# A change to a kernel

A Trainium2 kernel in raw Bass. Each change is traced through the code before it is run; then its result is given, and at the end why.

## The inputs

From the reference program:

~~~python
D_MODEL = 1024
BATCH = 1
SEQ = 256
DEPTH = 2
D_FF = 2816
RET_HEADS = 4
RET_QK_DIM = 128
RET_V_DIM = 128
RET_CHUNK = 128
MLA_HEADS = 8
MLA_NOPE = 64
MLA_ROPE = 32
MLA_V = 64
Q_LORA = 256
KV_LORA = 128
Q_BLOCK = 128
ROPE_THETA = 10000.0
EPS = 1e-6
RET_Q_W = RET_HEADS * RET_QK_DIM
RET_V_W = RET_HEADS * RET_V_DIM
IN_SPLITS = [RET_Q_W, RET_Q_W, RET_V_W, RET_V_W, Q_LORA, KV_LORA, MLA_ROPE]
IN_WIDTH = sum(IN_SPLITS)
IN_OFFSETS = list(np.cumsum(IN_SPLITS)[:-1])
MIX_WIDTH = RET_HEADS * RET_V_DIM + MLA_HEADS * MLA_V
DEPTH_2 = 1
GRID_W = 64
ATTN_HEADS = 8
ATTN_KV_HEADS = 2
GQA_GROUP = ATTN_HEADS // ATTN_KV_HEADS
HEAD_DIM = 64
ROPE_AXIS_DIM = HEAD_DIM // 2
HGRN_HEADS = 4
HGRN_DK = 128
HGRN_DV = 128
HGRN_CHUNK = 32
HGRN_SCALE = HGRN_DK ** -0.5
N_GROUPS = 4
EXPERTS_PER_GROUP = 8
N_EXPERTS = N_GROUPS * EXPERTS_PER_GROUP
TOP_K = 2
D_EXPERT = 512
ATTN_Q_W = ATTN_HEADS * HEAD_DIM
ATTN_KV_W = ATTN_KV_HEADS * HEAD_DIM
HGRN_K_W = HGRN_HEADS * HGRN_DK
def setup_inputs(seed=0):
    out = dict(first_inputs(seed))
    for name, value in second_inputs(seed + 1).items():
        if name != "x":
            out[name + "_2"] = value
    return out
def setup_inputs(seed=0):
    import zlib
    import numpy as np
    out = dict(_drawn_inputs(seed))
    spreads = {}
    factors = {'ret_head_norm': 3.318,
     'q_lat_norm': 7.483,
     'kv_lat_norm': 6.282,
     'qn_nope': 5.081,
     'qn_rope': 8.0,
     'kn_nope': 8.0,
     'kn_rope': 8.0,
     'g_mix_2': 3.902,
     'q_norm_2': 8.0,
     'k_norm_2': 8.0,
     'hgrn_norm_2': 18.97,
     'lb_fwd_2': 3.49,
     'lb_bwd_2': 3.903,
     'b_router_group_2': 30.456,
     'b_router_expert_2': 64.0,
     'g_ffn_2': 8.0,
     'w_router_group_2': 3.465,
     'w_router_expert_2': 3.402,
     'w_exp_gate_2': 3.228,
     'w_exp_up_2': 3.019,
     'w_exp_down_2': 3.013}
    for name, (base, spread) in spreads.items():
        noise = np.random.default_rng([zlib.crc32(name.encode()), seed]).standard_normal(out[name].shape)
        drawn = base * np.exp(spread * noise) if base else spread * noise
        out[name] = __import__('jax').numpy.asarray(drawn.astype(out[name].dtype))
    for name, factor in factors.items():
        out[name] = (out[name] * factor).astype(out[name].dtype)
    return out
~~~

## The kernel

This version passes the check below. Parts that the changes do not touch are left out, as marked.

~~~python
import math
from contextlib import ExitStack
import numpy as np
import concourse.bass as bass
from concourse import mybir
ACT = mybir.ActivationFunctionType
ALU = mybir.AluOpType
F32 = mybir.dt.float32
F32R = mybir.dt.float32r
I32 = mybir.dt.int32
AX = mybir.AxisListType.X
P = 128
D = 1024
S = 256
T = S // P
KC = D // P
# ... lines 17 to 26 left out
MH, NOPE, ROPE = 8, 64, 32
# ... lines 28 to 31 left out
AH, AKV, AD = 8, 2, 64
GH, GD, GC = 4, 128, 32
# ... lines 34 to 37 left out
NG, EG, NE, FE = 4, 8, 32, 512
BS = 32
Q = P // BS
MAXB = 2 * S // BS + NE
FK = FE // P
LOGITS = NG + NE
# ... lines 44 to 46 left out
def constants():
# ... lines 48 to 59 left out
    same = np.arange(P)[:, None] // GC == np.arange(P)[None, :] // GC
# ... lines 61 to 68 left out
    before = np.triu(np.ones((P, P)), 1)
    square = np.concatenate([before, np.ones((P, P))], axis=1).astype(np.float32)
    return {"route": np.ascontiguousarray(route), "square": square, "axial": np.ascontiguousarray(axial.astype(np.float32)), "reach": reach, "carry": np.ascontiguousarray(carry),
            "ident": np.eye(P, dtype=np.float32), "decay": decay.astype(np.float32),
# ... lines 73 to 75 left out
def program(nc, a, out, stages):
    with ExitStack() as ctx:
# ... lines 78 to 83 left out
        def at(name, shape, kb, dt=F32):
            return nc.alloc_sbuf_tensor_at(name, shape, dt, offset=base + int(kb * KB))
# ... lines 86 to 88 left out
        x = at("x", [P, T, D], 96)
        xn = at("xn", [P, T, D], 104)
        hboth = at("hboth", [P, KC, 2, S], 112, F32R)
        hhi, hlo = hboth[:, :, 0, :], hboth[:, :, 1, :]
        gain = at("gain", [P, D], 108)
# ... lines 94 to 96 left out
        gcols = at("gcols", [P, len(NORMS), KC], 207)
# ... lines 98 to 168 left out
        ident = at("ident", [P, P], 192)
# ... lines 170 to 184 left out
        expert_gu = [at(f"expert_gu{e}", [P, KC, Q, 2 * P], kb) for e, kb in enumerate((0, 48, 144))]
        expert_dn = [at(f"expert_dn{e}", [P, FK, D], kb + 32) for e, kb in enumerate((0, 48, 144))]
        kept_gu = [at(f"kept_gu{n}", [P, w, Q, 2 * P], kb) for n, (w, kb) in enumerate([(2, 128), (2, 136), (2, 96), (2, 112)])]
        hcol = at("hcol", [P, KC, S], 112)
        sink = at("sink", [P, D], 194.75)
        logits = at("logits", [P, T, LOGITS], 120)
        pick = at("pick", [P, T, 2, NE], 120.5)
        both = at("both", [P, T, NE], 122)
        place = at("place", [P, T, 2, NE], 122.25)
        e8 = at("e8", [P, T, NE], 122.75)
        g4 = at("g4", [P, T, 6, NG], 123)
        x8 = at("x8", [P, T, 6, EG], 123.25)
        blocks = at("blocks", [P, 3, NE], 123.75)
        fcum = at("fcum", [P, NE + 1], 125)
        cum = at("cum", [P, NE + 1], 124.25, I32)
        one = at("one", [P, T, 12], 124.5)
        diag = at("diag", [P, 8, P], 194.75)
        y_sb = at("y_sb", [P, D // Q], 206)
        h_e = at("h_e", [P, KC, BS], 121)
        e_th = at("e_th", [P, FE // Q], 202.25)
        e_sg = at("e_sg", [P, FE // Q], 202.75)
        e_hid = at("e_hid", [P, FE // Q], 126)
        e_hidT = at("e_hidT", [P, FK, BS], 126.5)
        take = at("take", [P, T, BS], 125.75)
        logitsT = at("logitsT", [P, S], 127)
        hits = at("hits", [P, 2 * T, BS], 125.25)
        w_router = at("w_router", [P, KC, LOGITS], 200)
        b_router = at("b_router", [P, LOGITS], 201.25)
        route = at("route", [P, 2 * NE + 2 * (MAXB + 1) + S // BS - 1], 192.5)
        square = at("square", [P, 2 * P], 193.5)
        rows4 = at("rows4", [P, 4, S], 194.75)
        give = at("give", [P, S], 198.75)
        give2 = at("give2", [P, S], 127)
        rel = at("rel", [P, 2 * T, MAXB + 1], 201.4375)
        pos_i = at("pos_i", [P, T], 205, I32)
        ang = at("ang", [P, T, NF], 142)
        turns = at("turns", [P, T, NF], 143)
        freq = at("freq", [P, NF], 144)
        sums = at("sums", [P, 2, MH, T], 205.25)
        bank = [ctx.enter_context(nc.psum_tensor(f"bank{i}", [P, 512], F32)) for i in range(8)]
        Y = bank[0:4]
        G_, U_ = bank[4:8:2], bank[5:8:2]
        TR = [bank[6], bank[7], bank[4], bank[5]]
        raw_landed = [[sem(f"raw_landed{p}{j}") for j in range(3)] for p in range(2)]
        hi_ready = sem("hi_ready")
        lo_ready = sem("lo_ready")
        split_used = sem("split_used")
        x_loaded = sem("x_loaded")
        consts_loaded = sem("consts_loaded")
# ... lines 234 to 257 left out
        x_ready = sem("x_ready")
        squares_ready = sem("squares_ready")
        xn_ready = sem("xn_ready")
# ... lines 261 to 343 left out
        logits_done = sem("logits_done")
        logits_copied = sem("logits_copied")
        expin_ready = sem("expin_ready")
        expout_ready = sem("expout_ready")
# ... lines 348 to 361 left out
        gathered = sem("gathered")
        he_ready = sem("he_ready")
# ... lines 364 to 392 left out
        def turned(i):
            return KC * i
# ... lines 395 to 471 left out
        def _(sp):
            sp.dma_start(ident[:], a["ident"]).then_inc(x_loaded, 16)
# ... lines 474 to 479 left out
            def ffn_batch(i, par, cols, wait):
                _, l, n = plan[i][0]
                wg, wu, wd = (a[f"ffn{n}_w_{w}"] for w in ("gate", "up", "down"))
                for j in range(3):
# ... lines 484 to 488 left out
                    else:
                        src = wd[l, bass.ds(cols * 2 * P, 2 * P), :].rearrange("(h p) n -> p h n", p=P)
                        dst = raw[:, par, j, :].rearrange("p (h n) -> p h n", n=D)
# ... lines 492 to 520 left out
            def gate_up(e, j, used):
                src = a["exp_gu"][bass.ds(e, 1), :, :].rearrange("e p n -> p (e n)")
                dst = expert_gu[j][:].rearrange("p k q n -> p (k q n)")
                n = KC * Q * P
# ... lines 525 to 532 left out
            if moe:
# ... lines 534 to 546 left out
                def kept_part(n, done):
                    c = slice(n * 4 * Q * P, (n + 1) * 4 * Q * P)
                    sp.dma_start(kept_gu[n][:].rearrange("p k q n -> p (k q n)"), a["exp_gu"][KEPT, :, c]).then_inc(done, 16)
                def gate_up_part(e, j, k0, k1, done):
                    c = slice(k0 * 2 * Q * P, k1 * 2 * Q * P)
# ... lines 552 to 583 left out
                sp.wait_ge(logits_done, 2)
                kept_part(3, kept_rest_landed)
                sp.wait_ge(squares_ready, 2 * (last + 1) + 2)
                sp.wait_ge(xn_ready, T)
                sp.wait_ge(logits_done, 4)
# ... lines 589 to 599 left out
            for t in range(T):
                for h in range(2):
                    if not moe:
                        sp.wait_ge(x_ready, 4 * len(stages) - 2 * (T - 1 - t))
                    elif h == 0:
                        sp.wait_ge(x_ready, 4 * len(plan) + t + 1)
                    else:
                        sp.wait_ge(xn_ready, 2 * T + t + 1)
                    sp.dma_start(out[0, t * P:(t + 1) * P, h * 512:(h + 1) * 512],
                                 (xn if moe else x)[:, t, h * 512:(h + 1) * 512]).then_inc(stored, 16)
            sp.wait_ge(stored, 32 * T)
        @block.gpsimd
        def _(gp):
# ... lines 613 to 624 left out
            for i, (st, b, m) in enumerate(plan):
                if st[0] == "mix2":
                    gp.wait_ge(x_ready, 4 * (i - 1))
# ... lines 628 to 646 left out
                if st[0] == "mid":
                    if last_mid is not None:
                        gp.wait_ge(x_ready, 4 * last_mid + 4)
# ... lines 650 to 689 left out
            if moe:
                gp.wait_ge(msc_ready, MH * kinds("mid") + 8)
                for dst, src in [
                    (w_router[:], a["router"]),
# ... lines 694 to 699 left out
                gp.dma_start(gain[:], a["g_ffn_2"][0:1, :].broadcast_to([P, D])).then_inc(tables_loaded, 16)
                rsqrt(T, nr[:, 0, :])
        @block.scalar
        def _(act):
            def split_hi(st, par, value, job, half, m, slot, inc=1):
# ... lines 705 to 708 left out
                nc.scalar.activation(slot_view(whi, slot, src), src, ACT.Copy).then_inc(hi_ready, inc)
            def norm_columns(i):
                if i == 0:
                    act.wait_ge(rest_loaded, 32)
                for k in range(KC):
# ... lines 714 to 716 left out
            def norm_square(i, t):
                act.wait_ge(x_ready, 4 * i + 2 * t - 2) if i else act.wait_ge(rest_loaded if t else x_loaded, 32)
                nc.scalar.activation(xn[:, t, :], x[:, t, :], ACT.Square,
                                     accum_out=small[:, 0, t:t + 1]).then_inc(squares_ready, 1)
            def row_scale(i):
                act.wait_ge(rcol_made, rcol_index(i) + 1)
                nc.scalar.activation(rcol[:], bank[7 if plan[i][0][0] == "mix2" else 0][:, 0:S], ACT.Copy).then_inc(rcol_ready, 1)
# ... lines 724 to 727 left out
            def ffn(i):
# ... lines 729 to 733 left out
                def window(c, o, r, last=False):
                    k = o // 2
                    act.wait_ge(split_used, OPEN + m - 4 + 3 * c)
                    nc.scalar.activation(gate_b[:, o % 2, :], G_[o % 2][:, S:2 * S], ACT.Copy).then_inc(lows_copied, 1)
# ... lines 738 to 740 left out
                    nc.scalar.activation(up_b[:, o % 2, :], U_[o % 2][:, S:2 * S], ACT.Copy).then_inc(lows_copied, 1)
                    act.wait_ge(actf_ready, base + c + 1)
                    nc.scalar.activation(act_hi[:, o % 2, :], act_f[:, o % 2, :], ACT.Copy).then_inc(acthi_ready, 1)
# ... lines 744 to 768 left out
            def mixer(i):
# ... lines 770 to 774 left out
                def turned_heads(o, t):
                    if o:
                        act.wait_ge(gkq_ready, 2 * z + 2)
                    for hh in range(2):
# ... lines 779 to 783 left out
                        else:
                            ins = nc.scalar.activation(dst, src, ACT.Copy)
                        ins.then_inc(mT_ready, 1)
                def turned_rows(o):
                    for t in range(T):
                        act.wait_ge(rtr_ready, 4 * z + 2 * o + t + 1)
                        nc.scalar.activation(qkT[o][:, :, t * P:(t + 1) * P],
                                             bank[(0, 1)[o] + 2 * t][:].rearrange("p (h c) -> p h c", c=P),
                                             ACT.Copy).then_inc(qkT_ready, 1)
# ... lines 793 to 801 left out
                def turned_weights(j):
                    for g in range(2):
                        act.wait_ge(ptr_ready, 8 * z + 2 * j + g + 1)
                        nc.scalar.activation(probT[j % 2][:, g, :], bank[(4, 6)[j % 2] + g][:, 0:3 * P], ACT.Copy).then_inc(pT_ready, 1)
                def high(j):
                    act.wait_ge(pv_ready, 4 * z + j + 1)
                    nc.scalar.activation(ymhi[:, j, :], bank[(4, 6)[j % 2]][:, 0:S], ACT.Copy).then_inc(ymhi_ready, 1)
# ... lines 809 to 816 left out
                for t in range(T):
                    act.wait_ge(lattr_ready, 2 * z + t + 1)
                    nc.scalar.activation(lat_hi[:, :, t * P:(t + 1) * P],
                                         bank[4 + t][:, 0:LAT].rearrange("p (k c) -> p k c", c=P),
                                         ACT.Copy).then_inc(lathi_ready, 1)
                splits(13)
                product(5)
                for t in range(T):
                    for h in range(2):
                        nc.scalar.activation(q[:, t, h * LAT:(h + 1) * LAT], bank[1 - t + 2 * h][:, 0:LAT], ACT.Copy).then_inc(q_ready, 1)
# ... lines 827 to 837 left out
                for t in range(T):
                    for h in range(2):
                        nc.scalar.activation(vm[:, t, h * S:(h + 1) * S].rearrange("p (h d) -> p h d", d=NOPE),
                                             bank[4 + 2 * t + h][:].rearrange("p (h d) -> p h d", d=P)[:, :, NOPE:P],
                                             ACT.Copy).then_inc(vm_ready, 1)
# ... lines 843 to 880 left out
                for t in range(T):
                    act.wait_ge(yrt_ready, 2 * z + t + 1)
                    nc.scalar.activation(hhi[:, 0:4, t * P:(t + 1) * P], bank[5 + 2 * t][:].rearrange("p (k c) -> p k c", c=P),
                                         ACT.Copy).then_inc(yrhi_ready, 1)
                splits(35)
            def mixer2(i):
# ... lines 887 to 916 left out
                def state_rows(d):
                    for t in range(T):
                        act.wait_ge(kst_ready, 2 * d + t + 1)
                        nc.scalar.activation(g_ksr[:, t, :], bank[2 + t][:], ACT.Copy).then_inc(ksr_ready, 1)
# ... lines 921 to 934 left out
                def turned_weights(j):
                    act.wait_ge(ptr_ready, 8 * kinds("mid") + 2 * j + 1)
                    nc.scalar.activation(a_pT[j][:, 0, :], bank[2 + 2 * (j % 2)][:], ACT.Copy).then_inc(apTa_ready, 1)
                def high(g, k0, k1, cols, src):
                    act.wait_ge(yt_ready, g + 1)
                    nc.scalar.activation(hhi[:, k0:k1, cols], src[:].rearrange("p (k c) -> p k c", k=k1 - k0), ACT.Copy).then_inc(yhi_ready, 1)
# ... lines 941 to 994 left out
                for g in range(3):
                    act.wait_ge(atr_ready, g + 1)
                    if g == 0:
                        nc.scalar.activation(aT_k[:], bank[2][:, 0:S], ACT.Copy).then_inc(aT_ready, 1)
                        nc.scalar.activation(aT_q[:, 0, :], bank[2][:, S:2 * S], ACT.Copy).then_inc(aT_ready, 1)
                    else:
                        nj = 2 if g == 1 else 1
                        nc.scalar.activation(aT_q[:, 2 * g - 1:2 * g - 1 + nj, :],
                                             bank[2 + g][:, 0:nj * S].rearrange("p (j c) -> p j c", c=S),
                                             ACT.Copy).then_inc(aT_ready, 1)
# ... lines 1005 to 1022 left out
                weights(3)
                splits(46)
                turned_weights(2)
                splits(47)
                turned_weights(3)
                splits(48)
                for g in range(2):
                    high(2 + g, 2 * g, 2 * g + 2, slice(0, S), bank[2 + g])
                splits(50)
                for c in range(2):
                    for t in range(T):
                        high(4 + 2 * c + t, 4 - 4 * c, 8 - 4 * c, slice(t * P, (t + 1) * P), bank[4 + 2 * c + t])
                    splits((53, 59)[c])
            def experts(i):
                n = turned(i)
                for t in range(T):
                    act.wait_ge(x_ready, 4 * i + 2 * t - 2)
                    if t:
                        act.wait_ge(squares_ready, 2 * i + 1)
                    nc.scalar.activation(sink[:], x[:, t, :], ACT.Square, accum_out=small[:, 0, t:t + 1]).then_inc(squares_ready, 1)
                    for h in range(2 if t == 0 else 1):
# ... lines 1044 to 1051 stand in the diff
                    nc.scalar.activation(xn[:, t, :], xn[:, t, :], ACT.Identity, scale=nr[:, 0, t:t + 1]).then_inc(xn_ready, 1)
                act.wait_ge(expin_ready, 1)
                nc.scalar.activation(g4[:, :, 1, :], g4[:, :, 0, :], ACT.Exp).then_inc(expout_ready, 1)
                act.wait_ge(expin_ready, 2)
                nc.scalar.activation(x8[:, :, 1, 0:1], x8[:, :, 0, 0:1], ACT.Exp).then_inc(expout_ready, 1)
                act.wait_ge(picks_ready, 2)
                for v_ in range(2):
                    for t in range(T):
                        ins = nc.scalar.activation(diag[:, 2 * (2 + v_) + t, :], ident[:], ACT.Identity, scale=one[:, t, 10 + v_:11 + v_])
                ins.then_inc(expout_ready, 1)
                for o in range(2):
                    act.wait_ge(rows_done, o + 1)
                    nc.scalar.activation(rows4[:, 2 - 2 * o:4 - 2 * o, :].rearrange("p v c -> p (v c)"), bank[7][:],
                                         ACT.Copy).then_inc(rows_ready, 1)
                act.wait_ge(cum_ready, 1)
                total = act.value_load(cum[0:1, NE:NE + 1], min_val=NE, max_val=MAXB)
                with act.Fori(0, total) as k:
                    act.wait_ge(gu_done, k + 1)
                    nc.scalar.activation(e_th[:], bank[4][:, 0:P], ACT.Tanh, scale=0.5).then_inc(eth_ready, 1)
                    act.wait_ge(ydown_done, k + 1)
                    nc.scalar.activation(y_sb[:], bank[5][:, 0:D // Q], ACT.Copy).then_inc(y_copied, 1)
                for t in range(T):
                    act.wait_ge(y_ready, ends_of(i) + 2 * t + 2)
                    nc.scalar.activation(xn[:, t, 512:1024], Y[2 * t + 1][:], ACT.Copy).then_inc(xn_ready, 1)
# ... lines 1076 to 1096 left out
        def _(dve):
# ... lines 1098 to 1134 left out
            def norm_columns(i):
                if i == 0:
                    dve.wait_ge(rest_loaded, 32)
                for k in range(KC):
# ... lines 1139 to 1142 left out
            def norm_mean(i):
                dve.wait_ge(squares_ready, 2 * i + 2)
                root([mean_eps(0, T, D)])
# ... lines 1146 to 1162 left out
            def update_row(i, scale, t):
                for h in range(2):
                    result(i, t, h)
                    by = nr[:, scale, t:t + 1] if isinstance(scale, int) else scale
                    nc.vector.scalar_tensor_tensor(x[:, t, h * 512:(h + 1) * 512], Y[2 * t + h][:], by,
                                                   x[:, t, h * 512:(h + 1) * 512],
                                                   ALU.mult, ALU.add).then_inc(x_ready, 1)
# ... lines 1170 to 1398 left out
            def mixer2(i):
# ... lines 1400 to 1634 left out
                nc.vector.tensor_tensor(w_router[:], w_router[:], gcols[:, i + 1, :].rearrange("p (k o) -> p k o", o=1).broadcast_to([P, KC, LOGITS]),
# ... lines 1636 to 1638 left out
                for t in range(T):
                    update_row(i, 0.5, t)
                    if t == 0:
                        dve.wait_ge(x_ready, 4 * i + 2)
                        nc.vector.tensor_tensor(xn[:, 0, :], x[:, 0, :], gain[:], ALU.mult).then_inc(xn_ready, 1)
            def experts(i):
                low = route[:, 0:NE]
                c = NE
                first_slot = route[:, c:c + MAXB + 1]
                c += MAXB + 1
                slot_of = route[:, c:c + MAXB + 1]
                c += MAXB + 1
                c += S // BS - 1
                ROUNDER = 1.5 * 2.0 ** 23
                iota = route[:, c:c + NE]
                V = nc.vector
                def value(j, t=slice(0, T)):
                    return one[:, t, j:j + 1]
                def first_of(hit, tmp, width, o):
                    ids = low[:, 0:width].rearrange("p (o w) -> p o w", o=1).broadcast_to([P, T, width])
                    link(V.tensor_tensor(tmp, hit, ids, ALU.mult))
                    link(V.tensor_reduce(value(o), tmp, AX, ALU.min))
                    link(V.tensor_tensor(hit, ids, value(o).broadcast_to([P, T, width]), ALU.is_equal))
                n = turned(i)
                dve.wait_ge(tr_ready, n + 4)
# ... lines 1664 to 1673 stand in the diff
                                              ALU.mult, ALU.add) for t in range(T)])
                V.memset(blocks[:, 2, :], ROUNDER)
                V.memset(fcum[:, 0:1], 0.0)
                V.memset(cum[:, 0:1].bitcast(F32), 0.0)
                def groups(w):
                    return w.rearrange("p t (g e) -> p t g e", g=NG)
                gl = logits[:, :, 0:NG]
                ge, gh, gt = (g4[:, :, o, :] for o in (1, 2, 3))
                link(V.tensor_reduce(value(0), gl, AX, ALU.max))
                V.tensor_tensor(g4[:, :, 0, :], gl, value(0).broadcast_to([P, T, NG]), ALU.subtract).then_inc(expin_ready, 1)
                link(V.tensor_tensor(gh, gl, value(0).broadcast_to([P, T, NG]), ALU.is_equal))
                first_of(gh, gt, NG, 3)
                in_group = gh.rearrange("p t (g o) -> p t g o", o=1).broadcast_to([P, T, NG, EG])
                link(V.tensor_tensor(groups(e8[:]), groups(logits[:, :, NG:]), in_group, ALU.mult))
                xs, h1, h2, tm = (x8[:, :, o, :] for o in (5, 2, 3, 4))
                link(V.tensor_reduce(xs, e8[:].rearrange("p t (g e) -> p t e g", g=NG), AX, ALU.add))
                link(V.tensor_reduce(value(4), xs, AX, ALU.max))
                link(V.tensor_tensor(h1, xs, value(4).broadcast_to([P, T, EG]), ALU.is_equal))
                first_of(h1, tm, EG, 6)
                link(V.scalar_tensor_tensor(tm, h1, -1e30, xs, ALU.mult, ALU.add))
                link(V.tensor_reduce(value(7), tm, AX, ALU.max))
                V.tensor_tensor(x8[:, :, 0, 0:1], value(7), value(4), ALU.subtract).then_inc(expin_ready, 1)
                link(V.tensor_tensor(h2, tm, value(7).broadcast_to([P, T, EG]), ALU.is_equal))
                first_of(h2, tm, EG, 8)
                link(*[V.tensor_tensor(groups(pick[:, :, e, :]), in_group,
                                       x8[:, :, 2 + e, :].rearrange("p t (o e) -> p t o e", o=1).broadcast_to([P, T, NG, EG]), ALU.mult)
                       for e in range(2)])
                V.tensor_tensor(both[:], pick[:, :, 0, :], pick[:, :, 1, :], ALU.add).then_inc(picks_ready, 1)
                dve.wait_ge(expout_ready, 1)
                link(V.tensor_reduce(value(1), ge, AX, ALU.add))
                dve.wait_ge(expout_ready, 2)
                second = x8[:, :, 1, 0:1]
                link(V.scalar_tensor_tensor(value(9), second, 1.0, value(1), ALU.add, ALU.mult))
                link(V.reciprocal(value(9), value(9)))
                V.tensor_scalar(value(10), value(9), 0.5, None, ALU.mult)
                V.scalar_tensor_tensor(value(11), second, 0.5, value(9), ALU.mult, ALU.mult).then_inc(picks_ready, 1)
                dve.wait_ge(counts_done, 1)
                before_me = bank[5][:, 0:T * NE].rearrange("p (t n) -> p t n", t=T)
                V.tensor_tensor(hits[:, 0:T, :], iota.rearrange("p (o s) -> p o s", o=1).broadcast_to([P, T, BS]),
                                before_me[:, :, 0:1].broadcast_to([P, T, BS]), ALU.is_equal).then_inc(take_step, 1)
                dve.wait_ge(take_step, 1)
                V.tensor_tensor(take[:], hits[:, 0:T, :], both[:, :, 0:1].broadcast_to([P, T, BS]), ALU.mult).then_inc(take_ready, 1)
                dve.wait_ge(counts_done, 2)
                link(V.tensor_scalar(blocks[:, 0, :], bank[7][:, 0:NE], 1.0, (BS - 1) / 2, ALU.max, ALU.add))
# ... lines 1718 to 1723 stand in the diff
                link(V.tensor_tensor(place[:], pick[:], e8[:].rearrange("p t (o n) -> p t o n", o=1).broadcast_to([P, T, 2, NE]), ALU.mult))
                link(V.tensor_reduce(one[:, :, 2:4], place[:], AX, ALU.add))
                link(V.tensor_tensor(rel[:].rearrange("p (t e) m -> p t e m", e=2),
                                     one[:, :, 2:4].rearrange("p t (e o) -> p t e o", o=1).broadcast_to([P, T, 2, MAXB + 1]),
                                     first_slot.rearrange("p (a o m) -> p a o m", a=1, o=1).broadcast_to([P, T, 2, MAXB + 1]), ALU.subtract))
                def tokens_to_slots(kk, value_):
                    V.tensor_tensor(hits[:], iota.rearrange("p (o s) -> p o s", o=1).broadcast_to([P, 2 * T, BS]),
                                    rel[:, :, kk].broadcast_to([P, 2 * T, BS]), ALU.is_equal).then_inc(take_step, 1)
# ... lines 1732 to 1741 stand in the diff
                ins.then_inc(diag_ready, 1)
                dve.wait_ge(rows_ready, 2)
                total = dve.value_load(cum[0:1, NE:NE + 1], min_val=NE, max_val=MAXB)
                with dve.Fori(0, total) as k:
                    tokens_to_slots(bass.ds(k + 1, 1), k + 2)
                    dve.wait_ge(eth_ready, k + 1)
                    V.scalar_tensor_tensor(e_sg[:], e_th[:], 1.0, bank[4][:, 0:P], ALU.add, ALU.mult).then_inc(block_step, 1)
                    dve.wait_ge(block_step, k * 3 + 1)
                    V.tensor_tensor(e_hid[:], e_sg[:], bank[4][:, P:2 * P], ALU.mult).then_inc(block_step, 1)
                    dve.wait_ge(block_step, k * 3 + 2)
                    V.transpose(e_hidT[:].rearrange("p k s -> p (k s)"), e_hid[:]).then_inc(ehid_ready, 1)
                    slots_to_columns(k + 2)
                    dve.wait_ge(given, k + 1)
                    V.scalar_tensor_tensor(give[:], rows4[:, 0, :], slot_of[:, bass.ds(k, 1)], rows4[:, 2, :], ALU.is_equal, ALU.mult)
                    V.scalar_tensor_tensor(give2[:], rows4[:, 1, :], slot_of[:, bass.ds(k, 1)], rows4[:, 3, :],
                                           ALU.is_equal, ALU.mult).then_inc(block_step, 1)
                    dve.wait_ge(block_step, k * 3 + 3)
                    V.tensor_tensor(give[:], give[:], give2[:], ALU.add).then_inc(give_ready, 1)
                for t in range(T):
                    dve.wait_ge(y_ready, ends_of(i) + 2 * t + 1)
                    V.tensor_copy(xn[:, t, 0:512], Y[2 * t][:]).then_inc(x_ready, 1)
# ... lines 1763 to 1799 left out
        def _(pe):
# ... lines 1801 to 1807 left out
            def norm_columns(i):
                for g in range(2):
                    for t in range(T):
                        if i:
                            pe.wait_ge(x_ready, 4 * (i - 1) + 2 * t + g + 1)
                        elif t:
                            pe.wait_ge(rest_loaded, 32)
                        for k in range(4 * g, 4 * g + 4):
                            ins = nc.tensor.transpose(turned_bank(i, k)[:, (k % 2) * S + t * P:(k % 2) * S + (t + 1) * P],
                                                      x[:, t, k * P:(k + 1) * P], ident[:])
                            if t == T - 1:
                                ins.then_inc(tr_ready, 1)
            def row_scale(i):
                pe.wait_ge(rb_ready, T * rcol_index(i) + T)
                for t in range(T):
                    ins = nc.tensor.matmul(bank[7 if plan[i][0][0] == "mix2" else 0][:, t * P:(t + 1) * P], rb[:, t, :], ident[:],
                                           start=True, stop=True)
                ins.then_inc(rcol_made, 1)
            def ffn(i):
# ... lines 1827 to 1832 left out
                def low_products(out_, wl, mm, used):
                    pe.wait_ge(lo_ready, mm + 1)
                    for k in range(KC):
                        ins = nc.tensor.matmul(out_[:, 0:S], wl[:, k, :], hhi[:, k, :], start=False, stop=k == KC - 1,
                                               skip_group_check=True)
                    ins.then_inc(split_used, used)
                def gate_up(o, mg, mu, sg_, su_, scale=False):
                    for e, (mm, slot) in enumerate([(mg, sg_), (mu, su_)]):
# ... lines 1841 to 1845 left out
                        for k in range(KC):
                            high_product(out_, wh, k)
                        low_products(out_, wl, mm, 1)
                def first_gate_up(mg, mu):
                    gate, up = ((G_[0], *parts(mg), mg, 1), (U_[0], *parts(mu), mu, 2))
                    for both in ([(gate,), (up,)] if i == 0 else [(gate, up)]):
                        for _, _, _, mm, _ in both:
                            pe.wait_ge(hi_ready, mm + 1)
                        for k in range(KC):
# ... lines 1855 to 1885 left out
            def mixer(i):
# ... lines 1887 to 1908 left out
                def turn_rows(o):
                    for t in range(T):
                        for h in range(RH):
                            ins = nc.tensor.transpose(bank[(0, 1)[o] + 2 * t][:, h * P:(h + 1) * P], rows[:, o, t, h * P:(h + 1) * P], ident[:])
                        ins.then_inc(rtr_ready, 1)
                def turn_heads(o, t):
                    for hh in range(2):
                        for h in range(4):
                            ins = nc.tensor.transpose(bank[(4, 6)[t] + hh][0:QD, h * P:(h + 1) * P],
                                                      (q, kf)[o][:, t, (4 * hh + h) * QD:(4 * hh + h + 1) * QD], ident[:])
# ... lines 1919 to 1931 left out
                def turn_weights(j):
                    for g in range(2):
                        pe.wait_ge(share_ready, 8 * z + 2 * j + g + 1)
                        for o in range(3):
                            ins = nc.tensor.transpose(bank[(4, 6)[j % 2] + g][:, o * P:(o + 1) * P],
                                                      prob[j % 2][:, g, o * P:(o + 1) * P], ident[:])
                        ins.then_inc(ptr_ready, 1)
                def weigh(j):
                    pe.wait_ge(pT_ready, 8 * z + 2 * j + 2)
                    o = bank[(4, 6)[j % 2]]
                    for g in range(2):
                        p_, c = slice(NOPE * g, NOPE * (g + 1)), slice((2 * j + g) * NOPE, (2 * j + g + 1) * NOPE)
                        nc.tensor.matmul(o[p_, 0:S], vm[:, 0, c], probT[j % 2][:, g, 0:S], start=True, stop=False,
                                         tile_position=(0, NOPE * g), skip_group_check=True)
                        ins = nc.tensor.matmul(o[p_, P:S], vm[:, 1, c], probT[j % 2][:, g, S:3 * P], start=False, stop=True,
                                               tile_position=(0, NOPE * g), skip_group_check=True)
# ... lines 1948 to 1960 left out
                for t in range(T):
                    for k in range(3):
                        ins = nc.tensor.transpose(bank[4 + t][:, k * P:(k + 1) * P], latn[:, t, k * P:(k + 1) * P], ident[:])
# ... lines 1964 to 2042 left out
                for t in range(T):
                    pe.wait_ge(yret_ready, 2 * z + t + 1)
                    for k in range(4):
                        ins = nc.tensor.transpose(bank[5 + 2 * t][:, k * P:(k + 1) * P], yr[:, t, k * P:(k + 1) * P], ident[:])
# ... lines 2047 to 2065 left out
            def mixer2(i):
# ... lines 2067 to 2102 left out
                def state_rows(d):
                    pe.wait_ge(ex2_ready, 4 * d + 3)
                    for t in range(T):
                        for h in range(GH):
                            ins = nc.tensor.transpose(bank[2 + t][:, h * P:(h + 1) * P], g_z[d][:, h, t * P:(t + 1) * P], ident[:])
# ... lines 2108 to 2125 left out
                def chunk_products(d, part):
                    t = part if d == 0 else 1 - part
                    some = [n % CPT for n in range(NCH) if n // CPT == t and n != (NCH - 1 if d == 0 else 0)]
                    for h in range(GH):
                        c = slice(h * GD, (h + 1) * GD)
                        for j in some:
                            pj = slice(GC * j, GC * (j + 1))
                            ins = nc.tensor.matmul(bank[2 + j][:, c], g_ksr[pj, t, c], g_v[pj, t, c], start=True, stop=True,
                                                   tile_position=(GC * j, 0))
                    ins.then_inc(kv2_ready, 1)
                def across(d, part):
# ... lines 2137 to 2139 left out
                    for h in range(GH):
                        c = slice(h * GD, (h + 1) * GD)
                        for s_ in range(max(4 * part, 1), 4 * part + 4):
                            n = s_ if d == 0 else NCH - 1 - s_
                            j = n % CPT
                            ins = nc.tensor.matmul(bank[t][GC * j:GC * (j + 1), c], g_l[d][:, h, n * GC:(n + 1) * GC],
                                                   state[d][s_ - 1][:, c], start=False, stop=False, tile_position=(0, GC * j),
                                                   skip_group_check=True)
                    ins.then_inc(o2_ready if d and part else inter_done, 1)
                def turn_heads():
                    pe.wait_ge(aqk_ready, 2)
                    for g, parts in enumerate((((4, 0), (0, 1)), ((1, 0), (2, 1)), ((3, 0),))):
                        for j, o in parts:
                            for t in range(T):
                                ins = nc.tensor.transpose(bank[2 + g][:, o * S + t * P:o * S + (t + 1) * P],
                                                          aqkv[:, t, j * P:(j + 1) * P], ident[:])
                        ins.then_inc(atr_ready, 1)
                def match(j):
                    for t in range(T):
                        for G in range(AKV):
                            g = slice(AD * G, AD * (G + 1))
                            ins = nc.tensor.matmul(bank[2 + 2 * (j % 2) + G][:, t * S:(t + 1) * S], aT_q[g, j, t * P:(t + 1) * P],
                                                   aT_k[g, :], start=True, stop=True, tile_position=(AD * G, 0))
                            if t == T - 1:
                                ins.then_inc(msc_ready, 1)
                def turn_weights(j):
                    for G in range(AKV):
                        pe.wait_ge(ashare_ready, 2 * j + G + 1)
                        for k in range(2):
                            for t in range(T):
                                ins = nc.tensor.transpose(bank[2 + 2 * (j % 2) + G][:, k * S + t * P:k * S + (t + 1) * P],
                                                          a_pr[j % 2][:, G, t, k * P:(k + 1) * P], ident[:])
                        ins.then_inc(ptr_ready, 1)
                def turn_rows(src, ready, value, banks, o=0):
                    for t in range(T):
                        pe.wait_ge(ready, value + t)
                        for k in range(4):
                            ins = nc.tensor.transpose(banks[t][:, k * P:(k + 1) * P], src[:, t, k * P:(k + 1) * P], ident[:])
# ... lines 2178 to 2244 left out
                for jj in range(2):
                    for j in range(2):
                        for k in range(2):
                            for G in range(AKV):
                                g = slice(AD * G, AD * (G + 1))
                                ins = nc.tensor.matmul(bank[2 + jj][g, j * S:(j + 1) * S], aqkv[:, k, 640 + G * AD:640 + (G + 1) * AD],
                                                       a_pT[2 * jj + j][:, G, k * S:(k + 1) * S], start=k == 0, stop=k == 1,
                                                       tile_position=(0, AD * G))
# ... lines 2253 to 2272 left out
                            wh, wl = (w[:, mm % SLOTS, :].rearrange("p (k n) -> p k n", n=512) for w in (whi, wlo))
                            for kk in range(2):
                                k = 2 * half + kk
                                s_ = slice(t * P, (t + 1) * P)
                                ins = three(Y[2 * t + c][:], hhi[:, k, s_], hlo[:, k, s_], wh[:, kk, :], wl[:, kk, :], False, k == 3, True)
                            if t == T - 1:
                                use(ins, 28 + c, half)
                            elif half:
                                ins.then_inc(y_ready, 1)
            def experts(i):
                for t in range(T):
                    for h in range(2):
                        pe.wait_ge(x_ready, 4 * (i - 1) + 2 * t + h + 1)
                        for k in range(4):
                            ins = nc.tensor.transpose(TR[2 * t + h][:, k * P:(k + 1) * P],
                                                      x[:, t, (4 * h + k) * P:(4 * h + k + 1) * P], ident[:])
                        ins.then_inc(tr_ready, 1)
                for t in range(T):
                    if t == 0:
                        pe.wait_ge(hhi_ready, turned(i) + 2)
                    else:
# ... lines 2294 to 2306 stand in the diff
                        ins = nc.tensor.matmul(Y[2 * t + h][:], ident[:], x[:, t, h * 512:(h + 1) * 512], start=True, stop=False,
                                               skip_group_check=True)
                ins.then_inc(logits_done, 1)
                def scatter(part, last):
                    for t, q_ in (((0, 0), (0, 2), (1, 1), (1, 3)), ((0, 1), (0, 3), (1, 0), (1, 2)))[part]:
                        rows_ = slice(BS * q_, BS * (q_ + 1))
                        ins = nc.tensor.matmul(Y[2 * t + q_ // 2][:, (q_ % 2) * S:(q_ % 2 + 1) * S], give[rows_, t * P:(t + 1) * P],
                                               y_sb[rows_, :], start=False, stop=last, tile_position=(BS * q_, 0),
                                               skip_group_check=True)
                        if last:
                            ins.then_inc(y_ready, 1)
                    return ins
                before, ones = square[:, 0:P], square[:, P:2 * P]
                pe.wait_ge(picks_ready, 1)
                nc.tensor.matmul(bank[5][:, 0:NE], before, both[:, 0, :], start=True, stop=True)
                nc.tensor.matmul(bank[5][:, NE:2 * NE], ones, both[:, 0, :], start=True, stop=False)
                nc.tensor.matmul(bank[5][:, NE:2 * NE], before, both[:, 1, :], start=False, stop=True).then_inc(counts_done, 1)
                nc.tensor.matmul(bank[7][:, 0:NE], ones, both[:, 0, :], start=True, stop=False)
                nc.tensor.matmul(bank[7][:, 0:NE], ones, both[:, 1, :], start=False, stop=True).then_inc(counts_done, 1)
                def rows(o):
                    nc.tensor.matmul(bank[7][:], ones, diag[:, 4 - 4 * o:8 - 4 * o, :].rearrange("p v c -> p (v c)"),
                                     start=True, stop=True).then_inc(rows_done, 1)
                def gather():
                    for t in range(T):
                        for q_ in range(Q):
                            ins = nc.tensor.matmul(bank[6][BS * q_:BS * (q_ + 1), 0:D // Q], take[:, t, :],
                                                   xn[:, t, q_ * (D // Q):(q_ + 1) * (D // Q)], start=t == 0, stop=t == 1,
                                                   tile_position=(0, BS * q_))
                    ins.then_inc(gathered, 1)
                pe.wait_ge(take_ready, 1)
                pe.wait_ge(xn_ready, 2 * T)
                gather()
                pe.wait_ge(consts_loaded, 32 + 16 * 8)
                def scatter_and_gather(k):
                    pe.wait_ge(give_ready, k + 1)
                    pe.wait_ge(y_copied, k + 1)
                    scatter(0, False).then_inc(half_given, 1)
                    pe.wait_ge(take_ready, k + 2)
                    gather()
                    pe.wait_ge(half_given, k + 1)
                    scatter(1, False).then_inc(given, 1)
                def ring_gu(j):
                    return lambda c, q_: expert_gu[j][:, c, q_, :]
                def kept_weights(c, q_):
                    return kept_gu[c // 2][:, c % 2, q_, :]
                def block_of(k, gu, gu_has, rest_has, j, landed, between, first=False):
                    pe.wait_ge(*gu_has)
                    pe.wait_ge(he_ready, k + 1)
                    for c in range(KC):
                        if c == KC // 2:
                            ins.then_inc(gu_half_done, 1)
                            if between:
                                scatter_and_gather(k)
                            if first:
                                pe.wait_ge(expout_ready, 3)
                                pe.wait_ge(cum_ready, 1)
                                rows(0)
                            pe.wait_ge(*rest_has)
                        if first and c == KC - 2:
                            pe.wait_ge(diag_ready, 1)
                            pe.wait_ge(rows_ready, 1)
                            rows(1)
                        for q_ in range(Q):
                            ins = nc.tensor.matmul(bank[4][BS * q_:BS * (q_ + 1), 0:2 * P], h_e[:, c, :], gu(c, q_),
                                                   start=c == 0, stop=c == KC - 1, tile_position=(0, BS * q_))
                    ins.then_inc(gu_done, 1)
                    if not between:
                        scatter_and_gather(k)
                    if first:
                        pe.wait_ge(rows_ready, 2)
                    pe.wait_ge(down_landed[j], landed)
                    pe.wait_ge(ehid_ready, k + 1)
                    for c in range(FK):
                        for q_ in range(Q):
                            ins = nc.tensor.matmul(bank[5][BS * q_:BS * (q_ + 1), 0:D // Q], e_hidT[:, c, :],
                                                   expert_dn[j][:, c, q_ * (D // Q):(q_ + 1) * (D // Q)],
                                                   start=c == 0, stop=c == FK - 1, tile_position=(0, BS * q_))
                    ins.then_inc(ydown_done, 1)
                def expert(e, j, round_, between=False, first=False, gu_j=None):
# ... lines 2386 to 2412 left out
            nc.tensor.transpose(bank[0][:, 0:P], ident[:], ident[:]).then_inc(split_used, OPEN)
# ... lines 2414 to 2421 left out
def kernel(**inputs):
# ... lines 2423 to 2430 left out
    gu = np.stack([w.reshape(NE, Q, KC, BS, Q, P).transpose(0, 1, 3, 2, 4, 5) for w in (gate, up)], axis=5)
    arrays["exp_gu"] = np.ascontiguousarray(gu.reshape(NE, P, 2 * KC * FE))
    arrays["exp_dn"] = np.ascontiguousarray(down.reshape(NE, Q, FK, BS, D).transpose(0, 1, 3, 2, 4).reshape(NE, P, FK * D))
    router = np.concatenate([group, expert], axis=1)
    arrays["router"] = np.ascontiguousarray(router.reshape(KC, P, LOGITS).transpose(1, 0, 2))
    norms = np.stack([np.asarray(inputs[n])[i // 3 if i < 6 else 0] for i, n in enumerate(NORMS)])
    heads = np.asarray(inputs["w_attn_branch_2"]).reshape(1, AKV, AH // AKV, AD, D)
    arrays["w_attn_branch_2"] = np.ascontiguousarray(heads.transpose(0, 2, 1, 3, 4).reshape(1, AH * AD, D))
    arrays["gcols"] = np.ascontiguousarray(norms.reshape(len(NORMS), KC, P).transpose(2, 0, 1))
# ... lines 2440 to 2442 left out
    out = nc.dram_tensor("out", (1, S, D), F32, kind="ExternalOutput").ap()
# ... lines 2444 to 2446 left out
~~~

## The check

Each version is built for the chip and then run in the instruction-level simulator with its race detector on. The run must end, and the outputs must be finite and agree with the reference within bounds. A version can fail by a data race, a semaphore race, a deadlock, NaN or inf, wrong values, a read of memory that it has not written, or a refusal by the build. The simulator fills memory that was never written with NaN and refuses most reads of bytes that still belong to an earlier tile.

## Change 1, to the kernel above

~~~diff
--- before.py
+++ after.py
@@ -1044,8 +1044,10 @@
                         act.wait_ge(tr_ready, n + 2 * t + h + 1)
                         nc.scalar.activation(hcol[:, 4 * h:4 * h + 4, t * P:(t + 1) * P],
                                              TR[2 * t + h][:].rearrange("p (k c) -> p k c", c=P), ACT.Copy).then_inc(hhi_ready, 1)
-                act.wait_ge(logits_done, 1)
-                nc.scalar.activation(logitsT[0:LOGITS, 0:P], bank[6][0:LOGITS, 0:P], ACT.Copy).then_inc(logits_copied, 1)
+                for t in range(T):
+                    act.wait_ge(logits_done, t + 1)
+                    nc.scalar.activation(logitsT[64:64 + LOGITS, t * P:(t + 1) * P], bank[6 + t][64:64 + LOGITS, 0:P],
+                                         ACT.Copy).then_inc(logits_copied, 1)
                 act.wait_ge(root_ready, roots_by(i) + 1)
                 act.wait_ge(xn_ready, T)
                 for t in range(T):
@@ -1664,10 +1666,12 @@
                 V.tensor_copy(hcol[:, 4:8, P:S], TR[3][:].rearrange("p (k c) -> p k c", c=P)).then_inc(hlo_ready, 1)
                 dve.wait_ge(squares_ready, 2 * i + 2)
                 root([mean_eps(0, T, D)])
+                dve.wait_ge(logits_done, 1)
+                V.tensor_copy(logitsT[0:LOGITS, 0:P], bank[6][0:LOGITS, 0:P]).then_inc(logits_copied, 1)
+                dve.wait_ge(x_ready, 4 * i)
+                V.tensor_tensor(xn[:, 1, :], x[:, 1, :], gain[:], ALU.mult).then_inc(xn_ready, 1)
                 dve.wait_ge(logits_done, 2)
                 V.tensor_copy(logitsT[0:LOGITS, P:S], bank[7][0:LOGITS, 0:P]).then_inc(logits_copied, 1)
-                dve.wait_ge(x_ready, 4 * i)
-                V.tensor_tensor(xn[:, 1, :], x[:, 1, :], gain[:], ALU.mult).then_inc(xn_ready, 1)
                 dve.wait_ge(root_ready, roots[0])
                 dve.wait_ge(logits_done, 3)
                 link(*[V.scalar_tensor_tensor(logits[:, t, :], bank[4][:, t * LOGITS:(t + 1) * LOGITS], nr[:, 0, t:t + 1], b_router[:],
@@ -1718,6 +1722,10 @@
                 link(V.tensor_scalar(blocks[:, 1, :], blocks[:, 0, :], 1.0 / BS, ROUNDER, ALU.mult, ALU.add))
                 link(V.tensor_tensor_scan(fcum[:, 1:NE + 1], blocks[:, 1, :], blocks[:, 2, :], 0.0, ALU.add, ALU.subtract))
                 V.tensor_copy(cum[:, 1:NE + 1], fcum[:, 1:NE + 1]).then_inc(cum_ready, 1)
+                def slots_to_columns(value_):
+                    dve.wait_ge(gathered, value_)
+                    V.transpose(h_e[:].rearrange("p k s -> p (k s)"), bank[6][:, 0:D // Q]).then_inc(he_ready, 1)
+                slots_to_columns(1)
                 first_block = fcum[:, 0:NE].rearrange("p (o n) -> p o n", o=1).broadcast_to([P, T, NE])
                 link(V.scalar_tensor_tensor(e8[:], first_block, float(BS), bank[5][:, 0:T * NE].rearrange("p (t n) -> p t n", t=T),
                                             ALU.mult, ALU.add))
@@ -1732,10 +1740,6 @@
                     dve.wait_ge(take_step, value_)
                     by_token = hits[:].rearrange("p (t e) s -> p t e s", e=2)
                     V.tensor_tensor(take[:], by_token[:, :, 0, :], by_token[:, :, 1, :], ALU.add).then_inc(take_ready, 1)
-                def slots_to_columns(value_):
-                    dve.wait_ge(gathered, value_)
-                    V.transpose(h_e[:].rearrange("p k s -> p (k s)"), bank[6][:, 0:D // Q]).then_inc(he_ready, 1)
-                slots_to_columns(1)
                 for v, col in enumerate((2, 3)):
                     for t in range(T):
                         ins = V.tensor_scalar(diag[:, 2 * v + t, :], ident[:], one[:, t, col:col + 1], None, ALU.mult)
@@ -2294,13 +2298,15 @@
                         pe.wait_ge(hhi_ready, turned(i) + 3)
                         pe.wait_ge(hlo_ready, turned(i) + 1)
                     for k in range(KC):
-                        ins = nc.tensor.matmul(bank[6 + t][0:LOGITS, 0:P], w_router[:, k, :], hcol[:, k, t * P:(t + 1) * P],
-                                               start=k == 0, stop=k == KC - 1)
+                        o = 64 * (k % 2)
+                        ins = nc.tensor.matmul(bank[6 + t][o:o + LOGITS, 0:P], w_router[:, k, :], hcol[:, k, t * P:(t + 1) * P],
+                                               start=k < 2, stop=k >= KC - 2, tile_position=(0, o))
                     ins.then_inc(logits_done, 1)
-                pe.wait_ge(logits_copied, 2)
-                for t in range(T):
-                    ins = nc.tensor.transpose(bank[4][:, t * LOGITS:(t + 1) * LOGITS], logitsT[0:LOGITS, t * P:(t + 1) * P],
-                                              ident[0:LOGITS, 0:LOGITS])
+                for t in range(T):
+                    pe.wait_ge(logits_copied, 2 * t + 2)
+                    for o in (0, 64):
+                        ins = nc.tensor.matmul(bank[4][:, t * LOGITS:(t + 1) * LOGITS], logitsT[o:o + LOGITS, t * P:(t + 1) * P],
+                                               ident[o:o + LOGITS, o:o + LOGITS], start=o == 0, stop=o > 0, tile_position=(o, 0))
                 ins.then_inc(logits_done, 1)
                 for t in range(T):
                     for h in range(2):
~~~

### Trace

1. The hunks, in order.
 - ACT `experts`: one copy of `bank[6][0:36,0:P]` becomes two, t=0 and 1. They copy `bank[6+t][64:100,0:P]` to `logitsT[64:100, t*P:(t+1)*P]`, each behind `logits_done` t+1, each adding 1 to `logits_copied`.
 - DVE, logits: a copy of `bank[6][0:36,0:P]` is added behind `logits_done` 1. The `xn[:,1,:]` multiply moves between it and the old copy of bank 7. Each copy adds 1 to `logits_copied`.
 - DVE, blocks: `slots_to_columns` and its call with 1 move up, to directly after `cum_ready`.
 - DVE, later: the old definition and call go.
 - PE: the router products alternate between partitions 0 and 64 of `bank[6+t]`. The transposes of `logitsT` become pairs of matmuls into `bank[4]`, with a per-t wait on `logits_copied`.

2. PE router products. `LOGITS` is 4+32=36. For k=0,2,4,6, o=0 and the output is partitions 0 to 35, quadrants 0 and 1. For k=1,3,5,7, o=64 and the output is 64 to 99, quadrants 2 and 3. Do the two groups clear each other? `start=k < 2` gives one start per group, at k=0 and k=1, and the Trainium skill's PSUM page makes a clear act on the bank and the quadrants written. The pairs {0,1} and {2,3} are disjoint. Stops fall at k=6 and k=7. Column tiles may write different partitions of one bank at once. The operands are SBUF and the output is PSUM. Closed.

3. `ins.then_inc(logits_done, 1)` sits on k=7 only. Is k=6, which ends the low group, finished then? The Trainium skill's TensorE page says matmuls start and complete in program order, so the increment covers both halves.

4. ACT and DVE read bank 6 after `logits_done` 1, possibly together: ACT in partitions 64 to 99, DVE in 0 to 35. Those are different quadrants, so no collision follows. Bank 7 has the same split at `logits_done` 2. While bank 6 is read, PE writes bank 7, another bank. Destination rows of `logitsT` are disjoint by partition. Partition starts are 0 and 64.

5. The semaphore `logits_copied`. Its increments are now four: ACT t=0 (call A0), ACT t=1 (A1), DVE bank 6 (D0), DVE bank 7 (D1). PE waits `pe.wait_ge(logits_copied, 2 * t + 2)`: 2 at t=0 and 4 at t=1. In the old code there were two increments in all and a wait for 2, so the value named exactly both copies.
 At t=0 PE reads `logitsT[0:36, 0:P]`, written by D0, and `logitsT[64:100, 0:P]`, written by A0. Does the value 2 imply A0 and D0?

6. Run by hand. PE issues both router groups before it reaches the first `logits_copied` wait, so `logits_done` reaches 2 without any copy. ACT: wait 1, A0 (value 1), wait 2, A1. Between A0 and A1 ACT waits for nothing that DVE does after D0. DVE, before D0: `dve.wait_ge(squares_ready, 2 * i + 2)`, then `root([mean_eps(0, T, D)])`, then the wait on `logits_done` 1.
 If DVE is slow in the root, A0 and A1 make the value 2 and PE goes on with D0 not yet done. It then loads `logitsT[0:36,0:P]` while DVE may still write it. Nothing printed between these instructions orders A1 after D0. Symmetrically, D0, the `xn` multiply and D1 can make 2 without A0. So the wait for 2 can be met by {A0,D0}, {A0,A1} or {D0,D1}.

7. Could an earlier wait close it? `pe.wait_ge(hlo_ready, turned(i) + 1)` for t=1 refers to the DVE copy of `hcol[:,4:8,P:S]`, which precedes the root and D0. It does not cover D0. ACT's A1 waits only on `logits_done` 2. `root_ready` and `xn_ready` waits of ACT come after A1. The suspicion stands: increments of two engines that are not ordered with each other or with the wait decide it. At t=1 the value 4 needs all four, so that wait is sound.

8. The paired matmuls into bank 4. For t=0: `lhsT=logitsT[0:36]`, `ident[0:36,0:36]`, `tile_position=(0,0)`; then rows 64 to 99 with `tile_position=(64,0)`, `start=False`. The sum of both halves lands in columns 0 to 35, which is the right value. Both write all 128 partitions of bank 4 from different row tiles, with no semaphore between. The Trainium skill's PSUM page says different row tiles may not access one bank at the same time and that software must keep them apart. `scatter` sends its four row tiles to four different Y banks and waits `half_given` before the second part. Here nothing of that sort stands between o=0 and o=64. This is a second fault, a bank conflict, and it comes after the wait of step 5 on the same queue.

9. Start flags in bank 4: t=1's start clears the bits of the bank, but the sum for t=0 is already complete, so its data stays. DVE reads at `logits_done` 3, which sits on the very last matmul. Closed.

10. The moved `slots_to_columns(1)`. It waits for `gathered` 1. PE's gather needs `take_ready` 1, which DVE issues before, and `xn_ready` 2T, which ACT makes after DVE's `xn[:,1,:]` multiply, also before. `counts_done` 2 precedes the gather on PE. No cycle arises. `h_e` at 121 takes 8*32*4 = 1024 bytes, up to 122; `pick` ends at 121 and `both` starts at 122. The first block's bank 4 write, freed by `he_ready`, follows DVE's read of the logits there.

11. ACT now waits for `logits_done` 2 before scaling `xn`. PE's t=1 products need `hlo_ready` and `hhi_ready`, both made earlier. No deadlock is seen.

12. Weighing. Two faults stand: the wait for `logits_copied` 2, which three different pairs of increments can satisfy, and the row tiles meeting in bank 4. The wait is reached first, and its ambiguity is structural in every schedule, while the row-tile overlap comes after it on the same queue. The forecast is a semaphore race at the first `logits_copied` wait, with the bank conflict as the next candidate.

Verdict before the run: it fails with a semaphore race (chance of passing: 4 in 100).

### Result

The version failed with a data race.

~~~text
PsumBankConflict: PSUM bank conflict (core 0): PE WRITE(bank4) and the earlier PE WRITE(bank4) both use PSUM bank 4, partitions 0-31, and nothing orders them: the earlier instruction is PE instruction #6217 and engine PE is only synchronized with PE instructions through #6208. PSUM collision: two Tensor Engine matmuls from different row tiles (stationary operands at SBUF partitions 0 and 64, tiling mode 64x128) write the same PSUM bank quadrant (partitions 0-127 and 0-127) without ordering. The PE array runs different row tiles of one tiling mode concurrently; on trn2 this is NRT error 1004 (PSUM_COLLISION) at 4 or more fp32 columns per matmul and silently wrong sums at 1-2 columns.
Prior Instruction I-8888 :  PE Matmult wait:S[logits_copied]>=2 out=[dt.float32@bank4_set:[[512, 128], [1, 36]]] in=[dt.float32@ident_159_set:[[128, 36], [1, 36]], dt.float32@logitsT_206_set:[[256, 36], [1, 128]]] start_tensor_calc=True stop_tensor_calc=False tile_size=(64, 128) tile_position=(0, 0) 
Current Instruction I-8889 :  PE Matmult out=[dt.float32@bank4_set:[[512, 128], [1, 36]]] in=[dt.float32@ident_159_set+8256:[[128, 36], [1, 36]], dt.float32@logitsT_206_set+16384:[[256, 36], [1, 128]]] start_tensor_calc=False stop_tensor_calc=True tile_size=(64, 128) tile_position=(64, 0) 
~~~

## Trying a fix

Step 8 found this: I-8888 and I-8889 are the o=0 and o=64 matmuls of t=0, row tiles 0 and 64 on bank 4. This repair puts a completion wait between neighbouring row tiles, also across t; step 6's ambiguous wait for 2 must become 4.

~~~diff
--- before.py
+++ after.py
@@ -2304,8 +2304,10 @@
                     ins.then_inc(logits_done, 1)
                 for t in range(T):
-                    pe.wait_ge(logits_copied, 2 * t + 2)
                     for o in (0, 64):
+                        pe.wait_ge(logits_copied, 4 + 2 * t + o // 64)
                         ins = nc.tensor.matmul(bank[4][:, t * LOGITS:(t + 1) * LOGITS], logitsT[o:o + LOGITS, t * P:(t + 1) * P],
                                                ident[o:o + LOGITS, o:o + LOGITS], start=o == 0, stop=o > 0, tile_position=(o, 0))
+                        if o == 0 or t < T - 1:
+                            ins.then_inc(logits_copied, 1)
                 ins.then_inc(logits_done, 1)
                 for t in range(T):
~~~

The wait for 4 needs all four copies, none of which waits for these matmuls. The first three matmuls then raise the count to 5, 6 and 7, and each next one waits for exactly that value, so no two row tiles meet in bank 4. The last matmul carries only `logits_done`. Each start follows a finished sum. Remaining risks are a left-out user of `logits_copied` and a fault hidden behind the moved `slots_to_columns(1)`; both look small. Chance of passing: 88 in 100.

The patched version passed the check.

The run confirms that the patched version passes the check; it was not run on a chip. The patch cures both faults, though no run tested the wait for 4 alone. "must become 4" is too strong: a semaphore per copying engine would also remove the ambiguity. The wait for 4 gives up starting the t=0 pair before the t=1 copies. That no left-out line uses `logits_copied` was a guess.

## Why change 1 failed

The rule stands in the message and on the Trainium skill's PSUM page: matmuls from different row tiles of one tiling mode may not write the same PSUM bank and quadrant at the same time, and software must order them. Before the change both transposes of `logitsT` into bank 4 read `logitsT[0:LOGITS, …]`, hence one row tile.

A chip can be expected to raise it too: the page measures error 1004 for such a pair at 4 or more fp32 columns, and here there are 36. This kernel on a chip is not run.

The trace in hindsight. Step 12 went wrong in its ranking. Step 8 had the fault that was reported: "Both write all 128 partitions of bank 4 from different row tiles, with no semaphore between".

Step 12 put the wait first, calling its ambiguity "structural in every schedule". The missing order on `logits_copied` is indeed in the code. The gap between o=0 and o=64 depends on no schedule: the two matmuls follow each other directly on PE.

No run shows the fault of step 6: the first run reports only the bank conflict. The patched version has neither fault. It waits for all four copies, and PE's own increments come after that wait.

What step 9 closes is the start flags and DVE's read at `logits_done` 3. Neither it nor step 8 names the second place of the fault: the o=64 matmul of t=0 and the o=0 matmul of t=1 also write bank 4 from different row tiles. The failing version's wait on `logits_copied` 4 does not order PE's writes to bank 4 against each other, since none of the four copies waits for a matmul into bank 4.

To carry over. When a change puts matmuls on different row tiles, as with `tile_position=(o, 0)`, check that matmuls from different row tiles of one tiling mode never write the same PSUM bank and quadrant without a wait or an explicit drain between them, even as one accumulation group.
